# A change to a kernel

A Trainium2 kernel in raw Bass. Each change is traced through the code before it is run; then its result is given, and at the end why.

## The inputs

From the reference program:

~~~python
D_MODEL = 1024
BATCH = 1
SEQ = 256
DEPTH = 2
GRID_W = 64
CTX_LEN = 256
N_EVEN = (DEPTH + 1) // 2
N_ODD = DEPTH // 2
C_HYENA = D_MODEL // 2
C_NA = D_MODEL - C_HYENA
NA_HEAD_DIM = 32
NA_HEADS = C_NA // NA_HEAD_DIM
NA_WIN_R = 8
NA_WIN_C = 16
NA_QB = 16
NA_BAND = NA_QB + NA_WIN_C
HYENA_ORDER = 2
HYENA_SHORT = 3
HYENA_EMB = 33
HYENA_BANDS = (HYENA_EMB - 1) // 2
HYENA_FILTER_HID = 64
HYENA_FAST_DECAY = 0.3
HYENA_SLOW_DECAY = 1.5
HYENA_TARGET = 1e-2
F_GROUPS = 4
D_FF = 2816
N_EXPERTS = 8
TOP_K = 2
D_FF_EXPERT = 3584
N_MOD = 6
EPS = 1e-6
NEG_INF = -1e30
N_MIXERS = 2
N_RET = (DEPTH + 1) // 2
N_S5 = DEPTH // 2
RET_HEADS = 4
RET_DK = D_MODEL // RET_HEADS
RET_DV = 2 * RET_DK
RET_QK = RET_HEADS * RET_DK
RET_V = RET_HEADS * RET_DV
RET_PROJ = 2 * RET_QK + 2 * RET_V
RET_CHUNK = 128
ROPE_BASE = 10000.0
S5_GROUP = 16
S5_GROUPS = D_MODEL // S5_GROUP
S5_STATE = 64
DT_MIN = 1e-3
DT_MAX = 1e-1
CONV_W = 3
_drawn_inputs = setup_inputs
def setup_inputs(seed=0):
    out = dict(first_inputs(seed))
    for name, value in second_inputs(seed + 1).items():
        if name != "x":
            out[name + "_2"] = value
    return out
def setup_inputs(seed=0):
    import zlib
    import numpy as np
    out = dict(_drawn_inputs(seed))
    spreads = {}
    factors = {'hy_f_b1': 2.96,
     'hy_f_b2': 3.605,
     'na_rpb': 4.767,
     's5_lam_re_2': 64.0,
     's5_log_dt_2': 120.672,
     's5_b_re_2': 192.016,
     's5_b_im_2': 23.382,
     's5_c_re_2': 172.856,
     's5_c_im_2': 25.269,
     'ffn_conv_b_2': 5.171,
     'final_norm_g_2': 22.693,
     'hy_f_freq': 3.258,
     's5_lam_im_2': 5.511,
     'hy_short_b': 2.702,
     'b_router': 2.708}
    for name, (base, spread) in spreads.items():
        noise = np.random.default_rng([zlib.crc32(name.encode()), seed]).standard_normal(out[name].shape)
        drawn = base * np.exp(spread * noise) if base else spread * noise
        out[name] = __import__('jax').numpy.asarray(drawn.astype(out[name].dtype))
    for name, factor in factors.items():
        out[name] = (out[name] * factor).astype(out[name].dtype)
    return out
~~~

## The kernel

This version passes the check below. Parts that the changes do not touch are left out, as marked.

~~~python
import math
from contextlib import ExitStack
import numpy as np
import concourse.bass as bass
from concourse import mybir
F32 = mybir.dt.float32
F32R = mybir.dt.float32r
I32 = mybir.dt.int32
U32 = mybir.dt.uint32
ACT = mybir.ActivationFunctionType
ALU = mybir.AluOpType
AX = mybir.AxisListType
P = 128
D = 1024
KD = D // P
SEQ = 256
# ... lines 17 to 32 left out
FF = 2816
FF_CHUNKS = FF // P
# ... lines 35 to 42 left out
RING = 7
TILE = 2048
# ... lines 45 to 53 left out
    def step(self, ins, sem=None):
        sem = sem or self.own
# ... lines 56 to 58 left out
    def link(self, ins, sem=None):
# ... lines 60 to 67 left out
class Stream:
    def __init__(self, items, landed, done, earlier, done_earlier):
        self.items, self.landed, self.done = items, landed, done
# ... lines 71 to 74 left out
    def need(self, pe, i):
        pe.wait_ge(self.landed[i % RING], 16 * (self.earlier[i % RING] + i // RING + 1))
    def wait_done(self, eng, i):
        eng.wait_ge(self.done, self.done_earlier + i + 1)
ADA_GROUPS = N_MOD * D // TILE
def ada_tiles(a, w, g):
    return [(f"ada{a}_{g}", w[P * k:P * (k + 1), TILE * g:TILE * (g + 1)], 1) for k in range(KD)]
# ... lines 82 to 85 left out
def row_tiles(name, w):
    rows = TILE * P // w.shape[1]
# ... lines 88 to 97 left out
def build(nc, A, out):
    with ExitStack() as ctx:
        def sb(name, shape, dt=F32):
            return ctx.enter_context(nc.sbuf_tensor(name, shape, dt))
        sems = {}
        def sem(name):
            if name not in sems:
                sems[name] = ctx.enter_context(nc.semaphore(name))
            return sems[name]
# ... lines 107 to 114 left out
        items += ada_tiles(1, wa[1], 0)
        for j in range(FF // 256):
            items += [col_tile("ffn_up", A["ffn_w1"][0], j), col_tile("ffn_up", A["ffn_w3"][0], j)]
        items += row_tiles("ffn_down", A["ffn_w2"][0])
        items += ada_tiles(1, wa[1], 1) + ada_tiles(1, wa[1], 2)
        items += row_tiles("four", A["w_fourier"][0])
        wb = A["ada_w_2"]
        items += ada_tiles(2, wb[0], 0) + ada_tiles(2, wb[0], 1)
        landed = [sem(f"landed{i}") for i in range(RING)]
        sa = Stream(items, landed, sem("tiles_done"), [0] * RING, 0)
        moe_first = len(items)
        moe_tiles = moe_order()
        assert len(moe_tiles) % RING == 0
        ri, wu, wd = A["ret_w_in_2"][0], A["ffn_w_up_2"], A["ffn_w_down_2"]
        def conv_ffn_tiles(layer):
            tiles = []
            for j in range(FF // 256):
                tiles += [col_tile(f"cf_up{layer}", wu[layer], FF // 256 + j), col_tile(f"cf_up{layer}", wu[layer], j)]
            return tiles + row_tiles(f"cf_down{layer}", wd[layer])
        items = [col_tile("ret_qk", ri, j) for j in range(8)]
        for n in range(8):
            items += half_tiles("ret_vg", ri, 2048 + BANK * n)
        items += ada_tiles(2, wb[0], 2)
        items += row_tiles("ret_out", A["ret_w_out_2"][0])
        items += ada_tiles(3, wb[1], 0)
        items += conv_ffn_tiles(0)
        items += [col_tile("s5_in", A["s5_w_in_2"][0], j) for j in range(4)]
        items += ada_tiles(3, wb[1], 1) + ada_tiles(3, wb[1], 2)
        items += row_tiles("glu", A["s5_w_glu_2"][0])
# ... lines 144 to 150 stand in the diff
        AD = sb("AD", [P, N_MOD * D])
        G = sb("G", [P, D])
        MODR = sb("MODR", [P, ADA_GROUPS, BANK])
        CB = sb("CB", [P, KD, 32])
        PICK = [sb(f"PICK{i}", [P, P]) for i in range(2)]
        ident = sb("ident", [P, P])
        ones = sb("ones", [P, P])
        vec = sb("vec", [P, 360])
        small = sb("small", [P, 160])
        small_i = sb("small_i", [P, 16], I32)
        ARENA = 22528
        arena_at = nc.sbuf_base
        arena = sb("arena", [P, ARENA])
        PS = [ctx.enter_context(nc.psum_tensor(f"bank{i}", [P, BANK], F32)) for i in range(8)]
        def at(off, *shape, parts=P):
            n = int(np.prod(shape))
            assert off + n <= ARENA
            v = arena[0:parts, off:off + n]
            names = "abcd"[:len(shape)]
            if len(shape) > 1:
                v = v.rearrange(f"p ({' '.join(names)}) -> p {' '.join(names)}",
                                **{k: s for k, s in zip(names[1:], shape[1:])})
            return v
        def slot(i):
            return ring[:, i % RING, :]
        def cols_of(i, k):
            return slot(i).rearrange("p (k n) -> p k n", k=k)
        def bank(i, a=None):
            return PS[i][:, :] if a is None else PS[i][:, :].rearrange("p (a b) -> p a b", a=a)
# ... lines 180 to 209 left out
        FW3 = at(3072, 4 * CH, parts=HY_HID)
        FEATS = at(5120, SEQ, parts=HY_EMB)
        FW1 = at(5376, HY_HID, parts=HY_EMB)
        FW2 = at(5440, HY_HID, parts=HY_HID)
        FV = at(5504, 4, parts=HY_HID)
        FA = [at(5632 + 256 * i, SEQ, parts=HY_HID) for i in range(5)]
# ... lines 216 to 234 left out
        YF = HT[:, :, :].rearrange("p a b -> p (a b)").rearrange("p (i n) -> p i n", i=4)
# ... lines 236 to 259 left out
        NORM = {n: i for i, n in enumerate(["hy", "ctx", "ffn", "four", "moe", "fin0", "ret", "cf0", "s5", "cf1", "fin1"])}
        TURN = {n: i for i, n in enumerate(["hy", "ctx", "ffn", "four", "moe", "ret", "cf0", "s5", "cf1"])}
        GB_LOADS = {n: i for i, n in enumerate(["hy", "ctx", "ffn", "four", "moe", "fin0", "fin1"])}
        RET_TILES = 2 * RET_HEADS
        HID_FFN, HID_CF = 0, [FF // 256, 2 * (FF // 256)]
        GAIN_USES = {"ffn": 2, "four": 3, "moe": 4, "fin0": 5, "fin1": 9}
        def parts(name, at_byte, off, *shape):
            return nc.alloc_sbuf_tensor_at(name, [P, *shape], F32R, offset=at_byte + 4 * off)
# ... lines 268 to 275 left out
        HALF = TILE // 2
        WH = [parts(f"w_high{i}", arena_at, HALF * i, HALF) for i in range(SPLIT)]
        WL = [parts(f"w_low{i}", arena_at, HALF * (SPLIT + i), HALF) for i in range(SPLIT)]
        MHTH = [parts(f"hidden_high{i}", arena_at, 8192 + 512 * i, 4, P) for i in range(2)]
        MHTL = [parts(f"hidden_low{i}", arena_at, 9216 + 512 * i, 4, P) for i in range(2)]
        MHTN = [at(10240 + 256 * i, 2, P) for i in range(2)]
        MHTX = [at(10752 + P * i, P) for i in range(2)]
        XGF = at(11008, KD, NARROW)
        XGX = at(11520, KD, EXTRA)
        XGH = parts("tokens_high", ad_at, 0, KD, P)
        XGL = parts("tokens_low", ad_at, D, KD, P)
        PM, PMX = at(11776, TT, P), at(12032, TT, EXTRA)
        PGW, PGN, PGX = (at(12096 + 256 * i, TT, P) for i in range(3))
        PGT = at(12864, 2, SEQ)
        PGTX = at(13376, SEQ)
        YE, YEX = at(13632, D), at(14656, SEQ)
        GTN, GTX = at(14912, BANK), at(15424, SEQ)
        WR = at(15680, KD, EXPERTS)
        BR8 = at(15744, EXPERTS)
        IOTA, IOTAN, IOTAX, BEFORE = (at(15752 + P * i, P) for i in range(4))
        CUR = at(16264, 4)
        PW = at(16268, 6, TT)
        hidden = HT[:, :, :].rearrange("p a b -> p (a b)")
        MS = [hidden[:, BANK * i:BANK * (i + 1)] for i in range(2)]
        MSX = [hidden[:, D + P * i:D + P * (i + 1)] for i in range(2)]
        def in_ad(off, *shape):
            n = int(np.prod(shape))
            v = AD[:, 4 * D + off:4 * D + off + n]
            return v if len(shape) == 1 else v.rearrange("p (a b) -> p a b", b=shape[1])
        LG, M8, IDXF, MASK = (in_ad(TT * E8 * i, TT, E8) for i in range(4))
        IDX = in_ad(TT * E8 * 4, TT, E8).bitcast(U32)
        OH = [in_ad(TT * E8 * (5 + i), TT, E8) for i in range(2)]
        SLOT, GATE, GT1 = (in_ad(TT * E8 * (7 + i), TT, E8) for i in range(3))
        MSUM = in_ad(160, E8)
        VALID, KIND0, KIND1, SUM0, SUM1, POS, EXPV, BYV = (in_ad(168 + CAND * i, CAND) for i in range(8))
        ROUND_N = in_ad(328, 8)
# ... lines 312 to 317 stand in the diff
        USED_FREE = SPLIT
        def half_of(kind, c, q):
            return 2 * tile_at[kind, c, 0] + q
        AHEAD = 4
        def all_rounds(eng, narrow, wide):
            eng.wait_ge(sem("route_ready"), 4)
            n_narrow = eng.value_load(small_i[0:1, COLS:COLS + 1], min_val=1, max_val=E8 - 1)
            n_wide = eng.value_load(small_i[0:1, COLS + 1:COLS + 2], min_val=1, max_val=E8 - 1)
            with eng.Fori(0, n_narrow) as g:
                narrow(g)
            with eng.Fori(0, n_wide) as j:
                wide(n_narrow + j, j)
            return n_narrow + n_wide
        def tile_landed(eng, g, i):
            j = moe_first + i
            eng.wait_ge(sa.landed[j % RING], g * (16 * NT // RING) + 16 * (j // RING + 1))
        def tile_wait(eng, g, i):
            eng.wait_ge(sem("tile_used"), g * NT + (RING + i + 1))
        def used_wait(eng, j, half):
            eng.wait_ge(sem("w_used"), j * HALVES + (USED_FREE + half + 1))
        def moe_load(act, e, i):
            kind, c, h = moe_tiles[i]
            if kind == "w2":
                src = A["moe_w2"][0].rearrange("e r n -> (e r) n")[bass.ds(e * FFE + (BANK * c + 256 * h), 256), :]
            else:
                src = A["moe_" + kind][0].rearrange("e r n -> (e r) n")[bass.ds(e * D + BANK * h, BANK), BANK * c:BANK * (c + 1)]
            j = moe_first + i
            act.dma_start(cols_of(j, 2 if kind == "w2" else 4), src.rearrange("(k p) n -> p k n", p=P)).then_inc(sa.landed[j % RING], 16)
# ... lines 346 to 353 left out
        def moe_tensor(pe, mod_rows):
            pe.wait_ge(sem("route_landed"), 64)
            for t in range(TT):
                for k in range(KD):
                    mm = pe.matmul(PS[0][:, 8 * t:8 * t + 8], HT[:, k, P * t:P * t + P], WR[:, k, :], start=k == 0, stop=k == KD - 1)
# ... lines 359 to 367 left out
            pe.matmul(PS[4][:, 1:2], ident[:, :], ones[:, 0:1], start=True, stop=True).then_inc(sem("tile_used"), RING)
# ... lines 369 to 386 left out
            def narrow(g):
                pe.wait_ge(sem("xg_low"), g + 1)
                for c in range(MOE_STEPS):
                    if c < MOE_CHUNKS:
                        if c >= 2:
                            pe.wait_ge(sem("moe_silu"), g * MOE_CHUNKS + (c - 1))
                        for h in range(2):
                            i = tile_at["w1", c, h]
                            tile_landed(pe, g, i)
                            w = cols_of(moe_first + i, 4)
# ... lines 397 to 415 left out
                    if c >= 2:
                        pe.wait_ge(sem("hid_turned"), g * MOE_CHUNKS + (c - 1))
                        for h in range(2):
                            i = tile_at["w2", c - 2, h]
                            tile_landed(pe, g, i)
                            w = cols_of(moe_first + i, 2)
# ... lines 422 to 428 left out
                    if c < MOE_CHUNKS:
                        if c == 1:
                            pe.wait_ge(sem("pgt_ready"), g + 1)
                        for h in range(2):
                            i = tile_at["w3", c, h]
                            tile_landed(pe, g, i)
                            w = cols_of(moe_first + i, 4)
# ... lines 436 to 446 left out
            def wide(g, j):
                def product(kind, c, q, b):
# ... lines 449 to 451 left out
                    for m in range(2):
                        if kind == "w2":
                            high, low, k, n = MHTH[c % 2], MHTL[c % 2], q, m
                            first, last = c == 0 and q == 0, c == MOE_CHUNKS - 1 and q == 3
                        else:
                            high, low, k, n = XGH, XGL, 2 * q + m, 0
                            first, last = k == 0, k == KD - 1
                        cols = slice(BANK * m, BANK * m + BANK)
                        o = bank(b + n)
                        pe.matmul(o, low[:, k, :], w_high[:, cols], start=first, stop=False)
                        pe.matmul(o, high[:, k, :], w_high[:, cols], start=False, stop=False)
                        mm = pe.matmul(o, high[:, k, :], w_low[:, cols], start=False, stop=last)
                    mm.then_inc(sem("w_used"), 1)
                def extra(kind, c, h, b):
                    w = cols_of(moe_first + tile_at[kind, c, h], 2 if kind == "w2" else 4)
# ... lines 467 to 540 left out
        def moe_scalar(act, ch):
# ... lines 542 to 544 left out
            def tokens_high():
                for i in range(2):
                    act.activation(XGF[:, 4 * i:4 * i + 4, :], bank(i, 4)[:, :, 0:NARROW], ACT.Copy)
                for i in range(2):
                    ins = act.activation(XGH[:, 4 * i:4 * i + 4, :], bank(i, 4), ACT.Copy)
# ... lines 550 to 559 left out
            def load_ahead(g, now, after, i):
                tile_wait(act, g, i + AHEAD - RING)
                moe_load(act, now if i + AHEAD < NT else after, (i + AHEAD) % NT)
            def narrow(g):
                now, after = experts_of(g)
                i = 0
                for c in range(MOE_STEPS):
                    until = tile_at["w1", c, 1] if c < MOE_CHUNKS else tile_at["w3", MOE_CHUNKS - 1, 1]
                    while i <= until + RING - AHEAD:
# ... lines 569 to 578 left out
                    if 1 <= c <= MOE_CHUNKS:
# ... lines 580 to 583 left out
                        act.activation(MHTN[(c - 1) % 2], PS[7][:, o:o + SEQ].rearrange("p (b n) -> p b n", b=2), ACT.Copy)\
# ... lines 585 to 588 left out
            def wide(g, j):
                now, after = experts_of(g)
                def split(kind, c, first=0, last=4):
                    for q in range(first, last):
# ... lines 593 to 598 left out
                        act.activation(WH[half % SPLIT][:, :], slot(moe_first + i)[:, HALF * (half % 2):HALF * (half % 2) + HALF], ACT.Copy)\
# ... lines 600 to 609 left out
                def hidden_high(c):
                    if 1 <= c <= MOE_CHUNKS:
# ... lines 612 to 615 left out
                        act.activation(MHTX[(c - 1) % 2], PS[3][:, P:2 * P], ACT.Copy)
                        act.activation(MHTH[(c - 1) % 2][:, :, :], bank(7, 4), ACT.Copy).then_inc(sem("hid_high"), 1)
                act.wait_ge(sem("extra_gathered"), 2 * j + 1)
                act.activation(XGX, PS[1][:, 0:SEQ].rearrange("p (k n) -> p k n", k=KD), ACT.Copy).then_inc(sem("extra_x"), 1)
# ... lines 620 to 641 left out
            act.activation(GT1[:, 0, :], M8[:, 0, :], ACT.Copy).then_inc(sem("ring_free"), 1)
        def moe_vector(dve, ch, mod_ready):
# ... lines 644 to 669 left out
            for i in range(2):
                link(dve.tensor_copy(EXPV[:, E8 * i:E8 * i + E8], IOTA[:, 0:E8]))
                link(dve.tensor_copy(IOTAN[:, NARROW * i:NARROW * i + NARROW], IOTA[:, 0:NARROW]))
                h = slice(64 * i, 64 * i + 64)
                link(dve.tensor_copy(GTN[h, :], ada_part(5)[h, BANK * i:BANK * i + BANK]))
            for i in range(4):
                link(dve.tensor_scalar(IOTAX[:, EXTRA * i:EXTRA * i + EXTRA], IOTA[:, 0:EXTRA], float(WIDE), None, ALU.add))
                h = slice(32 * i, 32 * i + 32)
# ... lines 678 to 685 left out
            link(dve.tensor_tensor(out=KIND1, in0=VALID, in1=KIND0, op=ALU.subtract))
            for total, kind in ((SUM0, KIND0), (SUM1, KIND1)):
                link(dve.tensor_tensor_scan(total, ones[:, 0:CAND], kind, 0.0, ALU.mult, ALU.add))
            last = slice(CAND - 1, CAND)
# ... lines 690 to 692 left out
            link(dve.tensor_tensor(out=ROUND_N[:, 0:1], in0=ROUND_N[:, 2:3], in1=ROUND_N[:, 1:2], op=ALU.subtract))
# ... lines 694 to 725 left out
            def tokens_low():
                dve.tensor_tensor(out=XGL[:, 0:4, :], in0=bank(0, 4), in1=XGH[:, 0:4, :], op=ALU.subtract)
                dve.tensor_tensor(out=XGL[:, 4:8, :], in0=bank(1, 4), in1=XGH[:, 4:8, :], op=ALU.subtract).then_inc(sem("xg_low"), 1)
            pick(link, slice(0, 1))
# ... lines 730 to 761 left out
            def wide(g, j):
                def split(kind, c, first=0, last=4):
                    for q in range(first, last):
# ... lines 765 to 767 left out
                        dve.tensor_tensor(out=WL[half % SPLIT][:, :], in0=slot(i)[:, HALF * (half % 2):HALF * (half % 2) + HALF],
                                          in1=WH[half % SPLIT][:, :], op=ALU.subtract).then_inc(sem("w_lo"), 1)
                def hidden_low(c):
                    dve.wait_ge(sem("hid_high"), j * MOE_CHUNKS + (c + 1))
                    dve.tensor_tensor(out=MHTL[c % 2][:, :, :], in0=bank(7, 4), in1=MHTH[c % 2][:, :, :], op=ALU.subtract)\
# ... lines 773 to 805 left out
                for n in range(2):
                    c = slice(BANK * n, BANK * n + BANK)
# ... lines 808 to 857 left out
        S5Y = HT
        GLS = at(20480, BANK)
        GLT = at(20992, BANK)
        def b2_pool(pool, ch, gain, mod_bias):
# ... lines 862 to 870 left out
            for k in range(6):
# ... lines 872 to 879 left out
                pool.tensor_tensor(out=c1, in0=c1, in1=a, op=ALU.subtract)
# ... lines 881 to 900 left out
        def ret_turn_evac(act, ch, h):
            for t in range(TT):
                act.wait_ge(sem("ret_turned"), 2 * h + t + 1)
                ch.step(act.activation(OTT[:, 4 * h:4 * h + 4, P * t:P * t + P], bank(4 + t, 4), ACT.Copy), sem("ott_ready"))
# ... lines 905 to 914 left out
        def s5_vector(dve, ch, tt, ts, stt, to_period, gain_of, scale_shift, turn_evac, mod_ready, mod_here):
# ... lines 916 to 919 left out
            turn_evac("s5", HT)
# ... lines 921 to 934 left out
            tt(fi, t0, t1, ALU.subtract)
            tt(fi, fi, den, ALU.mult)
            dve.wait_ge(sem("s5_table"), 6)
            for h in range(2):
                tiles = slice(16 * h, 16 * h + 16)
# ... lines 940 to 945 left out
                dve.tensor_tensor(out=c1, in0=c1, in1=TTMP[0], op=ALU.subtract)
# ... lines 947 to 952 left out
            stt(CFI, CTMP[0], -1.0, CFI, ALU.mult, ALU.subtract, sem("s5_c"))
            tt(CFR, CFR, CTMP[1], ALU.subtract, sem("s5_c"))
# ... lines 955 to 961 left out
            def carry():
# ... lines 963 to 966 left out
                tt(S5_CARRY[:, 0, :], t0, t1, ALU.subtract)
# ... lines 968 to 970 left out
            for i in range(S5_STEPS):
# ... lines 972 to 983 left out
                tt(SV[:, 1, :], SM[0][:, 1, :], SM[1][:, 0, :], ALU.subtract)
# ... lines 985 to 988 left out
                for s in range(2):
                    for m in range(2):
                        c = slice(P * m, P * m + P)
# ... lines 992 to 1001 left out
            gain_of("cf1", "scale", ada_part(4))
            for t in range(TT):
                for n in range(2):
                    c = slice(BANK * n, BANK * n + BANK)
# ... lines 1006 to 1011 left out
        def _(sp):
            def load(st, i, after=None):
                if i >= RING:
                    st.wait_done(sp, i - RING)
                name, src, k = st.items[i]
                sp.dma_start(slot(i).rearrange("p (k n) -> p k n", k=k),
                             src.rearrange("(k p) n -> p k n", p=P)).then_inc(st.landed[i % RING], 16)
# ... lines 1019 to 1029 left out
        def _(pool):
# ... lines 1031 to 1081 left out
            gain("ffn", A["norm_g"][0, 1])
# ... lines 1083 to 1093 left out
        def _(pe):
            def turn(name):
                i = TURN[name]
# ... lines 1097 to 1100 left out
                            k = 4 * half + q
                            mm = pe.transpose(PS[2 * t + half][:, P * q:P * q + P], H[:, t, P * k:P * k + P], ident[:, :])
                        mm.then_inc(sem("norm_turned"), 1)
            def turned(name):
                i = TURN[name]
                pe.wait_ge(sem("ht_act"), 2 * (i + 1))
                pe.wait_ge(sem("ht_dve"), 2 * (i + 1))
            def mod_rows(st, a, g, first, last, b):
                for k in range(first, last):
                    i = st.first[f"ada{a}_{g}"] + k
                    st.need(pe, i)
                    for j in range(4):
                        mm = pe.matmul(PS[b][32 * j:32 * j + 32, :], CB[:, k, :], slot(i)[:, BANK * j:BANK * (j + 1)],
                                       start=k == 0, stop=k == KD - 1)
                    mm.then_inc(st.done, 1)
            def mod_spread(a, g, which, b=0):
                pe.wait_ge(sem("modr_ready"), 3 * a + g + 1)
                for j in range(4):
                    mm = pe.matmul(bank(b + j), PICK[which][32 * j:32 * j + 32, :], mod_row(a, g)[32 * j:32 * j + 32, :], start=True, stop=True)
                mm.then_inc(sem("mod_spread"), 1)
            def mod_taken(which):
                act_n, dve_n = mod_evacs(which)
                pe.wait_ge(sem("mod_act"), act_n)
                pe.wait_ge(sem("mod_dve"), dve_n)
            def columns(st, i, b, src):
                w = cols_of(i, 8)
                for m in range(2):
                    for k in range(KD):
# ... lines 1129 to 1134 stand in the diff
                    if wait:
                        wait(j)
                    i = base + j
                    st.need(pe, i)
                    w = cols_of(i, 2)
                    for t in range(TT):
                        for k in range(2):
                            for n in range(2):
                                mm = pe.matmul(bank(4 + 2 * t + n), lhs(2 * j + k)[:, P * t:P * t + P], w[:, k, BANK * n:BANK * n + BANK],
                                               start=j + k == 0, stop=j == tiles - 1 and k == 1)
                        if j == tiles - 1 and t == 0:
                            mm.then_inc(sem("rows_first"), 1)
                    mm.then_inc(st.done, 1)
            def gated_ffn(st, up, down, hid_base, third=None):
                base = st.first[up]
                for j in range(FF // 256):
                    if j == 2 and third:
                        third()
                    if j >= 2:
# ... lines 1154 to 1161 stand in the diff
            mod_rows(sa, 0, 0, 0, 2, 0)
            pe.wait_ge(sem("filter_landed"), 144)
            pe.matmul(PS[4][0:HY_HID, 0:SEQ], FW1, FEATS, start=True, stop=True).then_inc(sem("filter_out"), 1)
            mod_rows(sa, 0, 0, 2, 4, 0)
            pe.wait_ge(sem("filter_sin"), 1)
            pe.matmul(PS[5][0:HY_HID, 0:SEQ], FW2, FA[3], start=True, stop=True).then_inc(sem("filter_out"), 1)
            mod_rows(sa, 0, 0, 4, 6, 0)
            pe.wait_ge(sem("filter_sin"), 2)
            for t in range(TT):
                for n in range(4):
                    i = 4 * t + n
                    if i >= 4:
                        pe.wait_ge(sem("filter_ready"), i - 1)
                    pe.matmul(bank(4 + i % 4), FA[4][:, P * t:P * t + P], FW3[:, CH * n:CH * n + CH], start=True, stop=True)\
                        .then_inc(sem("filter_out"), 1)
            mod_rows(sa, 0, 0, 6, 8, 0)
            pe.wait_ge(sem("front_ready"), 6)
            mod_spread(0, 0, 0)
            pe.wait_ge(sem("filter_sin"), 4)
            pe.wait_ge(sem("pool_filled"), 3)
            for o in range(2):
                for c in range(4):
                    for s in range(4):
                        mm = pe.matmul(PS[4][:, 4 * o + c:4 * o + c + 1], ABS[:, o, s // 2, s % 2, P * c:P * c + P], ones[:, 0:1],
                                       start=s == 0, stop=s == 3)
            mm.then_inc(sem("filter_out"), 1)
            mod_taken((0, 0))
            mod_spread(0, 0, 1)
            def filter_spectrum(o):
# ... lines 1191 to 1204 left out
            pe.wait_ge(sem("ht_act"), 2)
            pe.wait_ge(sem("ht_dve"), 2)
# ... lines 1207 to 1209 left out
            for j in range(6):
                if j >= 4:
                    pe.wait_ge(sem("zc_ready"), j - 3)
                sa.need(pe, base + j)
                columns(sa, base + j, j % 4, HT).then_inc(sa.done, 1)
            pe.wait_ge(sem("ks_ready"), 8)
            base = sa.first["q_in"]
            for j in range(2):
                sa.need(pe, base + j)
                columns(sa, base + j, 4 + j, HT).then_inc(sa.done, 1)
            base = sa.first["k_in"]
            for j in range(2):
                if j:
                    pe.wait_ge(sem("zc_ready"), 6)
                sa.need(pe, base + j)
                columns(sa, base + j, 6 if j == 0 else 0, HT)
                columns(sa, base + j, 7 if j == 0 else 1, HCT).then_inc(sa.done, 1)
            base = sa.first["v_in"]
            pe.wait_ge(sem("qkv_ready"), 2)
            for h in range(2):
                sa.need(pe, base + h)
                w = cols_of(base + h, 4)
                for s in range(4):
                    src = HT if s < 2 else HCT
# ... lines 1234 to 1236 left out
                mm.then_inc(sa.done, 1)
# ... lines 1238 to 1304 left out
            def rows_behind(st, a, g, addition):
                pe.wait_ge(sem("x_part"), 3 * addition + 1)
                mod_rows(st, a, g, 0, KD, 4)
# ... lines 1308 to 1310 left out
            turn("ffn")
            turned("ffn")
            gated_ffn(sa, "ffn_up", "ffn_down", HID_FFN, lambda: mod_spread(1, 0, 0, 4))
# ... lines 1314 to 1317 left out
            for t in range(TT):
                for g in range(4):
# ... lines 1320 to 1322 left out
                    for k in range(2):
                        mm = pe.matmul(bank(b), HT[:, 2 * g + k, P * t:P * t + P], FOD[:, k, :], start=k == 0, stop=k == 1)
# ... lines 1325 to 1355 left out
            for j in range(RET_TILES):
# ... lines 1357 to 1360 left out
                sbm.need(pe, base + j)
                columns(sbm, base + j, j % 2, HT).then_inc(sbm.done, 1)
            base = sbm.first["ret_vg"]
            for n in range(8):
# ... lines 1365 to 1368 left out
                for h in range(2):
                    i = base + 2 * n + h
                    sbm.need(pe, i)
                    w = cols_of(i, 4)
                    for t in range(TT):
                        for k in range(4):
                            mm = pe.matmul(bank(2 + 2 * (n % 2) + t), HT[:, 4 * h + k, P * t:P * t + P], w[:, k, :],
                                           start=h + k == 0, stop=h == 1 and k == 3)
                    mm.then_inc(sbm.done, 1)
# ... lines 1378 to 1418 left out
            turn("cf0")
            turned("cf0")
            gated_ffn(sbm, "cf_up0", "cf_down0", HID_CF[0], lambda: mod_spread(3, 0, 1, 4))
# ... lines 1422 to 1425 left out
            for j in range(4):
                sbm.need(pe, base + j)
                columns(sbm, base + j, 4 + j, HT).then_inc(sbm.done, 1)
# ... lines 1429 to 1431 left out
            def s5_in(i):
                t, q, half, j = s5_step(i)
                rows = slice(64 * half, 64 * half + 64)
# ... lines 1435 to 1457 left out
            for i in range(S5_STEPS):
# ... lines 1459 to 1476 left out
                if i >= S5_GLU:
                    k, n = divmod(2 * (i - S5_GLU), 4)
                    if n == 0:
                        pe.wait_ge(sem("s5_gelu"), KD)
                        sbm.need(pe, glu + k)
# ... lines 1482 to 1485 left out
            for k in range(KD - 1):
                for n in range(4):
                    mm = glu_out(1, k, n)
                mm.then_inc(sbm.done, 1)
            sbm.need(pe, glu + KD - 1)
            for t in range(TT):
                for n in range(4):
                    mm = glu_out(t, KD - 1, n)
                mm.then_inc(sem("rows_first") if t == 0 else sbm.done, 1)
            turn("cf1")
            turned("cf1")
            gated_ffn(sbm, "cf_up1", "cf_down1", HID_CF[1])
        @block.scalar
        def _(act):
            ch = Chain(act, sem("act_chain"))
            def input_stats(x, landed, scratch, deviation):
                act.wait_ge(sem(landed), 16)
                for t in range(TT):
                    ch.link(act.activation(scratch[:, t, :], x[:, t, :], ACT.Square, accum_out=ss[:, t:t + 1]))
                    ch.step(act.activation(deviation[:, t:t + 1], ss[:, t:t + 1], ACT.Sqrt, scale=1.0 / D, bias=eps), sem("norm_std"))
            def mod_evac(which, first, b=0):
                act.wait_ge(sem("mod_spread"), spread_at(which))
                for j in range(4 if which in BY_ACT else 2):
                    ch.step(act.activation(first[:, BANK * j:BANK * (j + 1)], bank(b + j), ACT.Copy), sem("mod_act"))
            def norm_stats(x, count=None, addition=None):
                ch.step(act.activation(ss[:, 2:3], eps, ACT.Sqrt))
                for t in range(TT):
                    if addition is not None and t == 0:
                        act.wait_ge(sem("x_part"), 3 * addition + 2)
                    elif count is not None:
                        act.wait_ge(sem("x_ready"), count)
                    ch.link(act.activation(H[:, t, :], x[:, t, :], ACT.Square, accum_out=ss[:, t:t + 1]))
                    ch.step(act.activation(std[:, t:t + 1], ss[:, t:t + 1], ACT.Sqrt, scale=1.0 / D, bias=eps), sem("norm_std"))
            def turn_evac(name, dst):
                i = TURN[name]
                for t in range(TT):
                    act.wait_ge(sem("norm_turned"), 4 * i + 2 * t + 1)
                    ch.step(act.activation(dst[:, 0:4, P * t:P * t + P], bank(2 * t, 4), ACT.Copy), sem("ht_act"))
            def gated_ffn(st, up, hid_base, conv=None, spread=None):
# ... lines 1525 to 1530 stand in the diff
                    if j >= 2:
                        act.wait_ge(sem("hid_ready"), hid_base + j - 1)
                    if conv is None:
                        ch.step(act.activation(SIL[j % 2], bank(b, 2), ACT.Silu), sem("silu_done"))
                    else:
                        for m in range(2):
                            ch.step(act.activation(GC[j % 2][:, m, :], PS[b][:, SEQ * m:SEQ * m + SEQ], ACT.Identity,
                                                   scale=conv_w[conv][:, 2, 2 * j + m:2 * j + m + 1],
                                                   bias=conv_b[conv][:, 2 * j + m:2 * j + m + 1]), sem("conv_tap"))
                        act.wait_ge(sem("conv_done"), (FF // 256) * conv + j + 1)
                        ch.step(act.activation(SIL[j % 2], GC[j % 2], ACT.Silu), sem("silu_done"))
            act.dma_start(X[:, :, :], A["x"][0].rearrange("(t p) d -> p t d", p=P)).then_inc(sem("x_landed"), 16)
            act.dma_start(CX, A["ctx"][0].rearrange("(t p) d -> p t d", p=P)).then_inc(sem("ctx_landed"), 16)
            act.wait_ge(sem("pool_filled"), 1)
            rows = A["b_ada"][0:1, :].rearrange("o (g j n) -> o g j n", g=ADA_GROUPS, j=4)
            for j in range(4):
                for r in range(2):
                    act.dma_start(MODR[32 * j + r:32 * j + r + 1, :, :], rows[:, :, j, :]).then_inc(sem("bias_landed"), 16)
            act.wait_ge(sem("front_ready"), 1)
            act.wait_ge(sem("vec_landed"), 16)
            ch.step(act.activation(csil, vec[:, 0:24], ACT.Silu), sem("c_silu"))
            for l in range(2):
                act.wait_ge(sem("filter_ready"), l + 1)
                ch.step(act.activation(FA[3 + l], FA[2], ACT.Sin), sem("filter_sin"))
            input_stats(X, "x_landed", H, std)
            input_stats(CX, "ctx_landed", HT[:, :, :].rearrange("p a b -> p (a b)").rearrange("p (t d) -> p t d", t=TT), std_ctx)
            act.wait_ge(sem("filter_ready"), 11)
            for o in range(2):
# ... lines 1559 to 1562 left out
            for i in range(4):
                act.wait_ge(sem("ks_done"), i + 1)
                ch.step(act.activation(KS[:, 0, i, :], bank(4 + i), ACT.Copy), sem("ks_ready"))
            turn_evac("hy", HT)
            for i in range(4, 8):
                act.wait_ge(sem("ks_done"), i + 1)
                ch.step(act.activation(KS[:, 1, i % 4, :], bank(i), ACT.Copy), sem("ks_ready"))
# ... lines 1570 to 1580 left out
            for j in range(2):
                sa.wait_done(act, base + j)
                for m in range(2):
                    src = PS[4 + j][:, SEQ * m:SEQ * m + SEQ].rearrange("p (r c) -> p r c", c=GRID_W)
                    dst = QT[:, 2 * j + m, :].rearrange("p (r c) -> p r c", c=GRID_W)[:, :, ::-1]
                    ins = act.activation(dst, src, ACT.Copy)
                ch.step(ins, sem("qkv_ready"))
            base = sa.first["k_in"]
            for j in range(2):
                sa.wait_done(act, base + j)
                for s, dst in enumerate((KT, KCT)):
                    ch.step(act.activation(dst[:, 2 * j:2 * j + 2, :], bank((6 if j == 0 else 0) + s, 2), ACT.Copy), sem("qkv_ready"))
            sa.wait_done(act, sa.first["v_in"] + 1)
            for s in range(4):
                ch.step(act.activation((V if s < 2 else VC)[:, s % 2, :], bank(2 + s), ACT.Copy), sem("qkv_ready"))
            for o in range(2):
                for t in range(TT):
                    act.wait_ge(sem("hy_turned"), 2 * o + t + 1)
                    ch.step(act.activation(VT[:, t, :], bank(t), ACT.Copy), sem("hy_vt"))
            def context_scores(it):
# ... lines 1601 to 1603 left out
                ch.step(act.activation(NS[it % 2][:, SEQ:2 * SEQ], PS[it % 2][:, SEQ:2 * SEQ], ACT.Copy, scale=HEAD_DIM ** -0.5), sem("na_ctx"))
            context_scores(0)
            for it in range(TT * HEADS):
# ... lines 1607 to 1616 left out
                ch.step(act.activation(backwards(NPT[it % 2]), PS[2 + it % 2][:, :].rearrange("p (r c) -> p r c", c=GRID_W), ACT.Copy), sem("na_pt"))
                if it in (HEADS + 2, TT * HEADS - 1):
                    t = it // (TT * HEADS - 1)
                    act.wait_ge(sem("na_o_turned"), t + 1)
                    ch.step(act.activation(backwards(NF[:, t]), PS[6 + t][:, :].rearrange("p (r c) -> p r c", c=GRID_W), ACT.Copy), sem("na_factor"))
# ... lines 1622 to 1624 left out
            turn_evac("ffn", HT)
            gated_ffn(sa, "ffn_up", HID_FFN, spread=(1, 0))
            norm_stats(X, 2, 1)
            turn_evac("four", HT)
            for i in range(0, 8, 2):
                act.wait_ge(sem("four_feat"), i + 1)
                ch.step(act.activation(FAB[:, i // 4, i % 4, :], bank(i), ACT.Copy), sem("four_ab_act"))
            for f in range(4):
# ... lines 1633 to 1635 left out
                ch.step(act.activation(FYT[:, 2 * f:2 * f + 2, :], bank(f, 2), ACT.Copy), sem("four_ab_act"))
            norm_stats(X, 3, 2)
            turn_evac("moe", HT)
# ... lines 1639 to 1643 left out
            turn_evac("ret", HT)
# ... lines 1645 to 1650 left out
            for n in range(8):
                sbm.wait_done(act, base + 2 * n + 1)
                for t in range(TT):
                    dst = (RV if n < 4 else SG)[:, t, n % 4, :]
                    ch.step(act.activation(dst, bank(2 + 2 * (n % 2) + t), ACT.Copy if n < 4 else ACT.Silu), sem("vg_ready"))
# ... lines 1656 to 1663 left out
            turn_evac("cf0", HT)
            gated_ffn(sbm, "cf_up0", HID_CF[0], 0, (3, 0))
# ... lines 1666 to 1671 left out
            turn_evac("s5", HT)
            base = sbm.first["s5_in"]
            for j in range(4):
                sbm.wait_done(act, base + j)
                ch.step(act.activation(UT[:, 2 * j:2 * j + 2, :], bank(4 + j, 2), ACT.Copy), sem("s5_u"))
# ... lines 1677 to 1693 left out
            turn_evac("cf1", HT)
            gated_ffn(sbm, "cf_up1", HID_CF[1], 1)
            norm_stats(X, 8, 5)
        @block.vector
        def _(dve):
# ... lines 1699 to 1732 left out
                        dve.wait_ge(sem("norm_turned"), 4)
                    stt(H[:, t, :], x[:, t, :], inv[:, t:t + 1], gain, ALU.mult, ALU.mult, sem("gain_used") if t == TT - 1 else None)
                    tt(H[:, t, :], H[:, t, :], shift, ALU.add, sem("norm_h"))
            def turn_evac(name, dst):
                i = TURN[name]
                for t in range(TT):
                    dve.wait_ge(sem("norm_turned"), 4 * i + 2 * t + 2)
                    link(dve.tensor_copy(dst[:, 4:8, P * t:P * t + P], bank(2 * t + 1, 4)), sem("ht_dve"))
            def mod_ready(st, a, g, b):
                st.wait_done(dve, st.first[f"ada{a}_{g}"] + KD - 1)
                dve.wait_ge(*((sem("mod_bias"), (192, 384, 448 if g == 0 else 576)[a - 1]) if a else (sem("bias_landed"), 128)))
                tt(mod_row(a, g), mod_row(a, g), bank(b), ALU.add, sem("modr_ready"))
            def mod_evac(which, second, b=0):
                dve.wait_ge(sem("mod_spread"), spread_at(which))
                for j in range(2):
                    link(dve.tensor_copy(second[:, BANK * j:BANK * (j + 1)], bank(b + 2 + j)), sem("mod_dve"))
            def mod_here(which):
                dve.wait_ge(sem("mod_act"), mod_evacs(which)[0])
            def mod_gain(g, gain):
                dve.wait_ge(sem("mod_spread"), g + 1)
                for j in range(2):
                    c = slice(BANK * j, BANK * (j + 1))
                    stt(gain[:, c], bank(2 + j), 1.0, gain[:, c], ALU.add, ALU.mult, sem("mod_dve"))
            def add_to_x(addition, st, last, gate, tmp):
                for t in range(TT):
                    if t == 0:
                        dve.wait_ge(sem("rows_first"), addition + (1 if addition < 5 else 2))
                    else:
                        st.wait_done(dve, last)
                    for n in range(2):
                        c = slice(BANK * n, BANK * n + BANK)
                        tt(tmp, bank(4 + 2 * t + n), gate[:, c], ALU.mult)
                        tt(X[:, t, c], X[:, t, c], tmp, ALU.add, sem("x_ready") if t + n == 2 else sem("x_part"))
            def gated_ffn(st, up, hid_base, conv=None, spread=None):
# ... lines 1767 to 1772 stand in the diff
                        mod_evac(spread, ada_part(1), 4)
                    if conv is not None:
                        k = (FF // 256) * conv + j
                        dve.wait_ge(sem("conv_tap"), 2 * k + 2)
                        for m in range(2):
                            c = 2 * j + m
                            g, o = GC[j % 2][:, m, :], SEQ * m
                            stt(g[:, 2:SEQ], PS[b][:, o:o + SEQ - 2], conv_w[conv][:, 0, c:c + 1], g[:, 2:SEQ], ALU.mult, ALU.add)
                            stt(g[:, 1:SEQ], PS[b][:, o:o + SEQ - 1], conv_w[conv][:, 1, c:c + 1], g[:, 1:SEQ], ALU.mult, ALU.add,
                                sem("conv_done") if m else None)
                    st.wait_done(dve, base + 2 * j + 1)
                    dve.wait_ge(sem("silu_done"), hid_base + j + 1)
                    tt(HID[:, 2 * j:2 * j + 2, :], SIL[j % 2], bank(b + 1, 2), ALU.mult, sem("hid_ready"))
            link(dve.memset(eps, EPS), sem("front_ready"))
            dve.wait_ge(sem("c_silu"), 1)
            dve.wait_ge(sem("pool_filled"), 2)
            for i in range(3):
                link(dve.tensor_copy(CB[:, :, i], csil[:, 8 * i:8 * i + 8]), sem("front_ready"))
            def pick_rows(i, r):
                link(dve.tensor_reduce(pick_row[:, i:i + 1], ident[:, :].rearrange("p (q r) -> p r q", r=32)[:, r, :], AX.X, ALU.add))
                link(dve.tensor_copy(PICK[i][:, :], pick_row[:, i:i + 1].to_broadcast([P, P])), sem("front_ready"))
            dve.wait_ge(sem("ident_landed"), 16)
            for i in range(2):
                pick_rows(i, i)
            dve.wait_ge(sem("filter_landed"), 144)
            for l in range(2):
                dve.wait_ge(sem("filter_out"), l + 1)
                ts(FA[0], PS[4 + l][0:HY_HID, 0:SEQ], FV[:, l:l + 1], FV[:, 2 + l:3 + l], ALU.add, ALU.mult)
# ... lines 1801 to 1815 left out
            turn_evac("hy", HT)
# ... lines 1817 to 1829 left out
            for o in range(2):
# ... lines 1831 to 1833 left out
                for f in range(2):
# ... lines 1835 to 1839 left out
                    tt(YF[:, f, :], YF[:, f, :], T4[0], ALU.subtract)
# ... lines 1841 to 1881 left out
            gain_of("ffn", "load", ada_part(4))
            add_to_x(0, sa, sa.first["mix"] + 3, ada_part(2), XT_MIX)
            scale_shift("ffn", X, ada_part(3))
            turn_evac("ffn", HT)
            gated_ffn(sa, "ffn_up", HID_FFN, spread=(1, 0))
            mod_here((1, 0))
            add_to_x(1, sa, sa.first["ffn_down"] + FF // 256 - 1, ada_part(5), XT)
            gain_of("four", "load", ada_part(1))
            scale_shift("four", X, ada_part(0))
            turn_evac("four", HT)
# ... lines 1892 to 1902 left out
            turn_evac("moe", HT)
# ... lines 1904 to 1912 left out
            turn_evac("ret", HT)
# ... lines 1914 to 1920 left out
            for j in range(RET_TILES):
# ... lines 1922 to 1927 left out
                tt(dst[:, 0, :], RM[0][:, 0, :], RM[1][:, 1, :], ALU.subtract)
                tt(dst[:, 1, :], RM[1][:, 0, :], RM[0][:, 1, :], ALU.add, sem("rot_out"))
            for h in range(RET_HEADS):
# ... lines 1931 to 1947 left out
                for t in range(TT):
                    ts(RON, bank(2 * (h % 2) + t), bn2[:, t, 0:1], grstd[:, t:t + 1], ALU.subtract, ALU.mult)
# ... lines 1950 to 1952 left out
            gain_of("cf0", "scale", ada_part(4))
            add_to_x(3, sbm, sbm.first["ret_out"] + 7, ada_part(2), RXT)
            scale_shift("cf0", X, ada_part(3))
            turn_evac("cf0", HT)
            gated_ffn(sbm, "cf_up0", HID_CF[0], 0, (3, 0))
            mod_here((3, 0))
            s5_angles(dve, tt, ts, to_period)
            add_to_x(4, sbm, sbm.first["cf_down0"] + FF // 256 - 1, ada_part(5), XT)
            s5_vector(dve, ch, tt, ts, stt, to_period, gain_of, scale_shift, turn_evac, mod_ready, mod_here)
            scale_shift("cf1", X, ada_part(3))
            turn_evac("cf1", HT)
            gated_ffn(sbm, "cf_up1", HID_CF[1], 1)
            add_to_x(5, sbm, sbm.first["cf_down1"] + FF // 256 - 1, ada_part(5), XT)
# ... lines 1966 to 2061 left out
~~~

## The check

Each version is built for the chip and then run in the instruction-level simulator with its race detector on. The run must end, and the outputs must be finite and agree with the reference within bounds. A version can fail by a data race, a semaphore race, a deadlock, NaN or inf, wrong values, a read of memory that it has not written, or a refusal by the build. The simulator fills memory that was never written with NaN and refuses most reads of bytes that still belong to an earlier tile.

## Change 1, to the kernel above

~~~diff
--- before.py
+++ after.py
@@ -144,7 +144,9 @@
         items += conv_ffn_tiles(1)
         sbm = Stream(items, [sem(f"landed_b{i}") for i in range(RING)], sem("tiles_done"), [0] * RING, moe_first)
         ring = sb("ring", [P, RING, TILE])
+        ring_at = nc.sbuf_base - 4 * RING * TILE
         X = sb("X", [P, TT, D])
+        h_at = nc.sbuf_base
         H = sb("H", [P, TT, D])
         HT = sb("HT", [P, KD, SEQ])
         ad_at = nc.sbuf_base
@@ -312,6 +314,17 @@
         AT_POS, AT_TMP = in_ad(336, COLS, CAND), in_ad(336 + COLS * CAND, COLS, CAND)
         SLOT_R, GATE_R = in_ad(720, TT, NEXT), in_ad(720 + TT * NEXT, TT, NEXT)
         EID_R = in_ad(720 + 2 * TT * NEXT, COLS)
+        UP = {"ffn_up": 0, "cf_up0": 1, "cf_up1": 2}
+        TURN_OF = {"ffn_up": "ffn", "cf_up0": "cf0", "cf_up1": "cf1"}
+        UP_HALVES = 4 * (FF // 256 - 1)
+        UP_HIGH = [parts(f"up_high{i}", arena_at, 14336 + HALF * i, 4, SEQ) for i in range(8)]
+        RING_LOW = parts("ring_low", ring_at, 0, RING, TILE)
+        HT_HIGH = parts("ht_high", arena_at, 8192, KD, SEQ)
+        HT_LOW = parts("ht_low", h_at, 0, KD, SEQ)
+        def low_of(i):
+            return RING_LOW[:, i % RING, :].rearrange("p (k n) -> p k n", k=KD)
+        def split_halves(j):
+            return [(2 * (j - 1) * 2 + h, 2 * j + h // 2, 4 * (h % 2)) for h in range(4)]
         NT = len(moe_tiles)
         HALVES = 2 * NT
         tile_at = {t: i for i, t in enumerate(moe_tiles)}
@@ -1129,6 +1142,15 @@
                         mm = pe.matmul(PS[b][:, SEQ * m:SEQ * m + SEQ], w[:, k, P * m:P * m + P], src[:, k, :],
                                        start=k == 0, stop=k == KD - 1)
                 return mm
+            def split_columns(i, n, b):
+                for m in range(2):
+                    o, c = PS[b][:, SEQ * m:SEQ * m + SEQ], slice(P * m, P * m + P)
+                    for k in range(KD):
+                        high, low = UP_HIGH[(n + k // 4) % 8][:, k % 4, c], low_of(i)[:, k, c]
+                        pe.matmul(o, high, HT_LOW[:, k, :], start=k == 0, stop=False)
+                        pe.matmul(o, high, HT_HIGH[:, k, :], start=False, stop=False)
+                        mm = pe.matmul(o, low, HT_HIGH[:, k, :], start=False, stop=k == KD - 1)
+                return mm
             def rows_out(st, name, lhs, tiles, wait=None):
                 base = st.first[name]
                 for j in range(tiles):
@@ -1154,8 +1176,13 @@
                         pe.wait_ge(sem("hid_ready"), hid_base + j - 1)
                     for s in range(2):
                         i = base + 2 * j + s
-                        st.need(pe, i)
-                        columns(st, i, 2 * (j % 2) + s, HT).then_inc(st.done, 1)
+                        if j == 0:
+                            st.need(pe, i)
+                            columns(st, i, s, HT).then_inc(st.done, 1)
+                        else:
+                            pe.wait_ge(sem("ht_low"), 2 * UP[up] + 2)
+                            pe.wait_ge(sem("up_low"), UP_HALVES * UP[up] + 4 * (j - 1) + 2 * s + 2)
+                            split_columns(i, 4 * (j - 1) + 2 * s, 2 * (j % 2) + s).then_inc(st.done, 1)
                 rows_out(st, down, lambda k: HID[:, k, :], FF // 256,
                          lambda j: pe.wait_ge(sem("hid_ready"), hid_base + j + 1))
             pe.wait_ge(sem("front_ready"), 4)
@@ -1525,6 +1552,18 @@
                 base = st.first[up]
                 for j in range(FF // 256):
                     b = 2 * (j % 2)
+                    if j == 0:
+                        for side in ("ht_act", "ht_dve"):
+                            act.wait_ge(sem(side), 2 * (TURN[TURN_OF[up]] + 1))
+                        for h in range(2):
+                            act.activation(HT_HIGH[:, 4 * h:4 * h + 4, :], HT[:, 4 * h:4 * h + 4, :], ACT.Copy).then_inc(sem("ht_high"), 1)
+                    if j + 1 < FF // 256:
+                        for n, tile, k in split_halves(j + 1):
+                            if k == 0:
+                                st.need(act, base + tile)
+                                if n >= 8:
+                                    st.wait_done(act, base + tile - 4)
+                            act.activation(UP_HIGH[n % 8][:, :, :], cols_of(base + tile, KD)[:, k:k + 4, :], ACT.Copy).then_inc(sem("up_high"), 1)
                     if j == 2 and spread:
                         mod_evac(spread, ada_part(0), 4)
                     st.wait_done(act, base + 2 * j)
@@ -1767,6 +1806,18 @@
                 base = st.first[up]
                 for j in range(FF // 256):
                     b = 2 * (j % 2)
+                    if j == 0:
+                        for side in ("ht_act", "ht_dve"):
+                            dve.wait_ge(sem(side), 2 * (TURN[TURN_OF[up]] + 1))
+                        for h in range(2):
+                            k = slice(4 * h, 4 * h + 4)
+                            dve.wait_ge(sem("ht_high"), 2 * UP[up] + h + 1)
+                            dve.tensor_tensor(out=HT_LOW[:, k, :], in0=HT[:, k, :], in1=HT_HIGH[:, k, :], op=ALU.subtract).then_inc(sem("ht_low"), 1)
+                    if j + 1 < FF // 256:
+                        for n, tile, k in split_halves(j + 1):
+                            dve.wait_ge(sem("up_high"), UP_HALVES * UP[up] + n + 1)
+                            dve.tensor_tensor(out=low_of(base + tile)[:, k:k + 4, :], in0=cols_of(base + tile, KD)[:, k:k + 4, :],
+                                              in1=UP_HIGH[n % 8][:, :, :], op=ALU.subtract).then_inc(sem("up_low"), 1)
                     if j == 0 and spread:
                         mod_ready(st, *spread, 4)
                     if j == 2 and spread:
~~~

### Trace

1. The hunks, in order.
- Setup: `ring_at` and `h_at` record the byte addresses of `ring` and `H`.
- Names: F32R views `UP_HIGH` (8 × 1024 words from arena 14336), `RING_LOW` over the ring, `HT_HIGH` at arena 8192, `HT_LOW` over `H`; also `low_of`, `split_halves`, `UP_HALVES`.
- PE helper: `split_columns`, three products per k into `PS[b]`.
- PE `gated_ffn`: j=0 is unchanged in substance; j≥1 waits on `ht_low` and `up_low` in place of `st.need`.
- ACT `gated_ffn`: writes `HT_HIGH`, then `UP_HIGH` for j+1; increments `ht_high` and `up_high`.
- DVE `gated_ffn`: writes `HT_LOW`, then `RING_LOW`; increments `ht_low` and `up_low`.

2. Addresses. The ring has 7 × 2048 words, 57344 bytes a partition, and `4 * RING * TILE` = 57344. Subtracted directly after the `ring` allocation, it gives the ring's base if no padding follows. `h_at` is read between `X` and `H`, in the same manner as the existing `ad_at`. `H` is TT × D = 2 × 1024 = 2048 words, and `HT_LOW` is KD × SEQ = 8 × 256 = 2048 words, an exact fit. `UP_HIGH[7]` spans 14336 + 7168 = 21504 to 22528 = `ARENA`, its exact end. `HT_HIGH` spans 8192 to 10240. There is no growth in SBUF.

3. Indexing. FF // 256 = 11. `split_halves(1)` gives n=0..3 on tiles 2,2,3,3 with k=0,4,0,4. `split_halves(5)` gives n=16..19 on tiles 10,10,11,11. `split_halves(10)` gives n=36..39 on tiles 20,20,21,21. The total is 40 = `UP_HALVES`. PE at j=5, s=1 passes n=18 and reads slots 18%8=2 and 19%8=3, matching n=18,19. Its wait is 16+2+2 = 20, meaning n=0..19 are done. At j=10, s=1 it waits for 40. For cf1 the base is 80 and the final wait is 120. These counts agree.

4. Does recycling `UP_HIGH` overwrite a live half? At n=8 (j=3, tile 6) ACT waits done for tile 2, whose halves were n=0,1. n=9 needs no further wait, being the same tile. n=10 (tile 7) waits for tile 3, which held n=2,3. At n=36 (tile 20) it waits for tile 16, which held n=28,29, and 28%8 = 36%8 = 4. DVE also reads these slots, but PE marked the tile done only after `up_low` covered both halves. Both readers are therefore ordered before the overwrite.

5. In-place ring writes. DVE replaces fp32 words of a slot with their low part while ACT must still read the originals. DVE waits `up_high >= ... + n + 1`, and each half is disjoint, so ACT's read of that half is complete; its read of the other half touches other words. `in0` and `out` name the same words in the same order, so no shifted overlap of the kind the Trainium skill's VectorE page describes arises, and a two-source op does not enter 2×_2P. j=0 tiles 0 and 1 are never split, and PE reads them as fp32.

6. Has PE lost the landing wait? For j≥1, `st.need` is gone, but ACT does `st.need(act, base + tile)` at k=0 of each tile; DVE follows ACT's completion and PE follows DVE's. The reload by SP waits for `st.wait_done(sp, i - RING)`, incremented by PE's last matmul. The next increment of `landed[i % RING]` is hence after ACT's wait. No increment can meet the wrong wait.

7. `HT_LOW` over `H`. Could PE still be transposing `H`? DVE waits `ht_act` and `ht_dve` at 2(i+1). Those increments follow waits on `norm_turned` through 4i+4, all four transposed groups. Afterwards `norm_stats` on ACT writes `H`; with an addition it waits `x_part >= 3 * addition + 2`, produced by DVE after `rows_first`, which trails every up projection on PE. Matmuls complete in program order by the Trainium skill's TensorE page, and their semaphores follow it. `H` is closed for the printed accessors.

8. `HT` itself is read by ACT, DVE and PE at j=0 after both halves are evacuated; the next `turn_evac` comes after this FFN. DVE's subtract waits for `ht_high` count 2·UP+h+1 (1,2 for ffn; 5,6 for cf1). PE waits for `ht_low` 2·UP+2 (2,4,6). The reads of data written by the same engine are covered by the `ht_act` or `ht_dve` wait, a semaphore guard being one of the cures that the VectorE page names for a stale same-engine read.

9. Deadlock at the start. ACT at j=0 splits tiles 2,3 before `SIL` 0; these need only loads, since four up tiles fit into seven slots and prior tiles are consumed by PE. DVE splits them before `mod_ready`, whose ada tiles precede `ffn_up` in the stream. PE at j=2 runs `third()`, needing `modr_ready` from DVE j=0, which depends on nothing from PE j=2.

10. Middle and last trips. At j=5 ACT splits j=6 (tiles 12,13) and waits done for tiles 8,9, PE's j=4. PE j=4 needs `hid_ready` base+3, which DVE gives in its j=2 trip, already possible. Ring slots for tile 13 need tile 6 done, PE's j=3. DVE at j=5 waits ACT's split of j=6, issued before `silu_done` j=5. At j=9 the split is j=10; at j=10 it is skipped. With conv, ACT sends `conv_tap` after its split and DVE awaits it after its own, so the order is the same on both sides. No cycle appears.

11. Arithmetic and operands. All three products have F32R on both sides; high·low + high·high + low·high omits only low·low, and `MHTH`/`WH` already use this form. `start` is set on the first matmul of k=0 and `stop` on the last of k=7. m=0 finishes before m=1 starts, so the bank-wide bit clear of `start` harms no open group. Banks are 2(j%2)+s, as before. ACT and DVE take only SBUF operands in the new work. `[P, 4, 256]` shapes match on every side.

12. Arena neighbours. Does anything live at 8192–10240 or 14336–22528 during an FFN? Printed names there: `WR`, `BR8`, `IOTA` and `BEFORE` (15680–16264), loaded for routing, and `GLS`/`GLT` (20480–21504), used before cf1. `GLS`/`GLT` look to be part of the preceding DVE work, before its cf1 turn. The moments of the routing loads, the S5 table loads on Pool, and the places of `HID`, `SIL`, `GC`, `FOD` and the conv taps are left out. The printed lines show no collision, and do not exclude one.

13. Weighing. Counts, slot recycling, ring turnover and ordering all close. The riskiest new access is DVE's in-place write of `low_of(...)`, closed by `dve.wait_ge(sem("up_high"), UP_HALVES * UP[up] + n + 1)` together with PE's `up_low` wait. What remains is an unseen tenant or prefetch in the arena, which could appear as a race or as a refused read. The forecast is that the version passes.

Verdict before the run: it passes the check (chance of passing: 70 in 100).

### Result

The version passed the check. It also gave the right result on a Trainium2 chip.

## Why change 1 passed

A near version failed with a data race:

~~~text
RaceCondition: Single-core race (core 0)
READ(HT) without proper synchronization with prior op WRITE(HT) which is Activation instruction #175, but this READ is only synchronized with Activation instructions through #174.
Prior Instruction I-9610 : ACT Activation wait:S[norm_turned]>=9 out=[dt.float32@HT_set:[[2048, 128], [256, 4], [1, 128]]] in=[dt.float32@bank0_set:[[512, 128], [1, 512]], 0, 1, 0] func=ActivationFunctionType.Copy  update:S[ht_act]++1
Current Instruction I-9614 : ACT Activation wait:S[ht_dve]>=6 out=[dt.float32r@ht_high_72_set:[[2048, 128], [1, 1024]]] in=[dt.float32@HT_set:[[2048, 128], [1, 1024]], 0, 1, 0] func=ActivationFunctionType.Copy  update:S[ht_high]++1
~~~

From that version to this one:

~~~diff
--- before.py
+++ after.py
@@ -1554,5 +1554,6 @@
                     b = 2 * (j % 2)
                     if j == 0:
-                        act.wait_ge(sem("ht_dve"), 2 * (TURN[TURN_OF[up]] + 1))
+                        for side in ("ht_act", "ht_dve"):
+                            act.wait_ge(sem(side), 2 * (TURN[TURN_OF[up]] + 1))
                         for h in range(2):
                             act.activation(HT_HIGH[:, 4 * h:4 * h + 4, :], HT[:, 4 * h:4 * h + 4, :], ACT.Copy).then_inc(sem("ht_high"), 1)
@@ -1807,5 +1808,6 @@
                     b = 2 * (j % 2)
                     if j == 0:
-                        dve.wait_ge(sem("ht_act"), 2 * (TURN[TURN_OF[up]] + 1))
+                        for side in ("ht_act", "ht_dve"):
+                            dve.wait_ge(sem(side), 2 * (TURN[TURN_OF[up]] + 1))
                         for h in range(2):
                             k = slice(4 * h, 4 * h + 4)
~~~

The place where the near version broke is the first read of `HT` in the `j == 0` branch. `HT[:, 0:4, :]` was written by ACT itself in `turn_evac`, so the copy into `HT_HIGH` is a same-engine read after write. What keeps it right is `for side in ("ht_act", "ht_dve")` with `act.wait_ge(sem(side), 2 * (TURN[TURN_OF[up]] + 1))`. For ffn the value is 2 * (2 + 1) = 6 on both semaphores.

The near version waited on `ht_dve` alone. Its message names I-9610, the ACT copy from bank 0 that increments `ht_act`, and I-9614, the ACT copy into `ht_high` waiting only for `ht_dve` >= 6. The DVE semaphore says nothing of ACT's own write.

The rule comes from the message: program order on ACT does not synchronize a read with its own earlier write. The Trainium skill's VectorE page measures stale same-engine reads, including a ScalarE accumulator output used as the next `scale`; it does not measure this plain tile copy. The near version on a chip: not run.

The added DVE wait on `ht_dve` covers the matching read of `HT[:, 4:8, :]`, which the `link` in DVE's own `turn_evac` already covered. There `ht_high`, which ACT raises after waiting for `ht_dve`, also gave an indirect order. Whether the checker would accept that alone: not run.

The trace in hindsight. The decisive step is 8, which names the same-engine reads and the `ht_act` or `ht_dve` wait that covers them. Step 13 ranks the in-place `low_of(...)` write as riskiest; its guard is real, but the near failure was at `HT`.

Step 12 is false as a list: "Printed names there: `WR`, `BR8`, `IOTA` and `BEFORE`" plus `GLS`/`GLT`. Also printed in those ranges are `MHTH` and `MHTL` (8192–10240), the tail of `YE` (to 14656), `YEX`, `GTN`, `GTX`, `IOTAN`, `IOTAX`, `CUR` and `PW`. The step also rests on left-out lines for the times of use and guesses at `GLS`/`GLT`. The passing run settles that doubt for the simulator; the chip gave the right result too.

To carry over. When a change makes an engine read a tile that it wrote itself along with another engine, check that its own write is covered as well as the other engine's: by a wait on its own completion semaphore, by an indirect order through an engine that waited for it, or by an explicit drain.
